# A change to a kernel

A Trainium2 kernel in Tile. Each change is traced through the code before it is run; then its result is given, and at the end why.

## The inputs

From the reference program:

~~~python
D_MODEL = 1024
BATCH = 1
SEQ = 1024
DEPTH = 1
D_MIX = D_MODEL
D_CONV = D_MIX // 2
CONV_GROUPS = 8
D_GLA = D_MIX - D_CONV
GLA_HEADS = 4
HEAD_V = D_GLA // GLA_HEADS
HEAD_K = HEAD_V // 2
D_GLA_K = GLA_HEADS * HEAD_K
GATE_RANK = 16
GATE_NORMALIZER = 16.0
CHUNK = 64
D_FF = 2816
CONV_WIDTH = 3
EPS = 1e-6
SPLIT_SIZES = (D_CONV, D_CONV, D_CONV,
               D_GLA_K, D_GLA_K, D_GLA, D_GLA,
               GATE_RANK, GATE_RANK)
D_IN = sum(SPLIT_SIZES)
N_MIXERS = 2
RMS_EPS = 1e-6
MLA_HEADS = 8
QK_NOPE_DIM = 128
QK_ROPE_DIM = 64
V_HEAD_DIM = 128
Q_LORA_RANK = 384
KV_LORA_RANK = 256
ROPE_THETA = 10000.0
Q_BLOCK = 128
MLA_WIDTH = MLA_HEADS * V_HEAD_DIM
MLA_QK_DIM = QK_NOPE_DIM + QK_ROPE_DIM
MLA_IN_WIDTH = Q_LORA_RANK + KV_LORA_RANK + QK_ROPE_DIM + MLA_WIDTH
HYENA_WIDTH = D_MODEL
HYENA_ORDER = 2
SHORT_CONV = 3
POS_EMB_DIM = 33
POS_BANDS = (POS_EMB_DIM - 1) // 2
FILTER_HIDDEN = 64
N_DIRS = 2
DECAY_TARGET = 1e-2
FAST_DECAY_PCT = 0.3
def setup_inputs(seed=0):
    out = dict(first_inputs(seed))
    for name, value in second_inputs(seed + 1).items():
        if name != "x":
            out[name + "_2"] = value
    return out
def setup_inputs(seed=0):
    import zlib
    import numpy as np
    out = dict(_drawn_inputs(seed))
    spreads = {}
    factors = {'gate_bias_fwd': 4.613,
     'gate_bias_bwd': 4.299,
     'l0_norm_2': 8.0,
     'l0_q_norm_2': 8.0,
     'l0_kv_norm_2': 8.0,
     'final_norm_2': 5.9}
    for name, (base, spread) in spreads.items():
        noise = np.random.default_rng([zlib.crc32(name.encode()), seed]).standard_normal(out[name].shape)
        drawn = base * np.exp(spread * noise) if base else spread * noise
        out[name] = jnp.asarray(drawn.astype(out[name].dtype))
    for name, factor in factors.items():
        out[name] = (out[name] * factor).astype(out[name].dtype)
    return out
~~~

## The kernel

This version passes the check below.

~~~python
import math
from contextlib import ExitStack
import concourse.bass as bass
import concourse.tile as tile
from concourse import mybir
from concourse.masks import make_identity
from concourse._compat import with_exitstack
F32 = mybir.dt.float32
F32R = mybir.dt.float32r
I32 = mybir.dt.int32
AF = mybir.ActivationFunctionType
ALU = mybir.AluOpType
AX = mybir.AxisListType
PSUM = bass.MemoryType.PSUM
DRAM = bass.MemoryType.DRAM
P = 128
L = 1024
D = 1024
NB = L // P
KT = D // P
D_CONV = 512
GLA_HEADS = 4
DK = 64
DV = 128
CHUNK = 64
NCH = L // CHUNK
D_FF = 2816
FF_T = D_FF // P
EPS = 1e-6
HEADS = 8
NOPE = 128
ROPE = 64
VD = 128
Q_RANK = 384
KV_RANK = 256
QT = Q_RANK // P
KVT = KV_RANK // P
SCALE = (NOPE + ROPE) ** -0.5
OFF_GB, OFF_GC, OFF_GV = 0, 512, 1024
OFF_Q, OFF_K, OFF_V, OFF_GO, OFF_LR = 1536, 1792, 2048, 2560, 3072
UNITS = ((0, 1, 2), (3, 4, 5), (6, 7))
class Block:
    def __init__(self, tc, a):
        self.tc, self.nc, self.a = tc, tc.nc, a
    def pool(self, ctx, name, bufs=1, **kw):
        return ctx.enter_context(self.tc.tile_pool(name=name, bufs=bufs, reuse_waits="tile", **kw))
    def psum(self, name="ps"):
        return self.ps.tile([P, 1024], F32, tag="ps", name=name)
    def bank(self, tag, name, bufs=None):
        return self.ps.tile([P, 512], F32, tag=tag, name=name, bufs=bufs)
    def split(self, src, hi, lo, scale=None):
        nc = self.nc
        if scale is None:
            return (nc.scalar.copy(hi, src).ins,
                    nc.vector.tensor_tensor(lo, src, hi.bitcast(F32), ALU.subtract).ins)
        else:
            nc.scalar.activation(hi, src, AF.Copy, scale=scale)
            nc.vector.scalar_tensor_tensor(lo, src, scale, hi.bitcast(F32), ALU.mult, ALU.subtract)
    def mm3(self, out, lh, ll, rh, rl, start, stop):
        mm = self.nc.tensor.matmul
        mm(out, lh, rh, start=start, stop=False)
        mm(out, lh, rl, start=False, stop=False)
        mm(out, ll, rh, start=False, stop=stop)
    def mean(self, ss, n, more=None, w=1):
        nc = self.nc
        ms = self.small.tile([P, 8], F32, tag="ms", name="ms")
        if more is None:
            nc.vector.tensor_scalar(ms[:, :w], ss, 1.0 / n, EPS, ALU.mult, ALU.add)
        else:
            nc.vector.scalar_tensor_tensor(ms[:, :w], ss, 1.0 / n, more[:, :w], ALU.mult, ALU.add)
        return ms
    def power(self, ms, w=1):
        r = self.small.tile([P, 8], F32, tag="rstd", name="rstd")
        self.nc.gpsimd.tensor_tensor(r[:, :w], ms[:, :w], self.mhalf[:, :w], ALU.pow)
        return r
    def rstd(self, ss, n, w=1):
        return self.power(self.mean(ss, n, w=w), w)
    def sumsq(self, src, junk):
        ss = self.small.tile([P, 1], F32, tag="ss", name="ss")
        self.nc.scalar.activation(junk, src, AF.Square, accum_out=ss)
        return ss
    def rows(self, *srcs):
        held = []
        def get():
            held.extend(self.row(s) for s in srcs if len(held) < len(srcs))
            return held
        return get
    def row(self, src, tag="grow", bufs=2):
        g = self.pp.tile([P, src.shape[-1]], F32, tag=tag, name="grow", bufs=bufs)
        self.nc.sync.dma_start(g, src.partition_broadcast(P))
        return g
    def weight(self, src, kt, m, view=None, out=None):
        nc = self.nc
        v = lambda t: t[:, :kt * m].rearrange("p (k m) -> p k m", k=kt)
        raw = v(self.wp.tile([P, 1024], F32, tag="wr", name="wr"))
        if view is None:
            nc.sync.dma_start(raw, src.rearrange("(k p) m -> p k m", p=P))
        else:
            for k in range(kt):
                nc.sync.dma_start(view(raw[:, k]), src[k])
        hi, lo = out or [v(self.wp.tile([P, 1024], F32R, tag=tag, name=tag)) for tag in ("wh", "wl")]
        self.split(raw, hi, lo)
        return hi, lo
    def cm_half(self, ps, w, j, m=P):
        for k in range(KT):
            self.mm3(ps[:m], w[0][:, k], w[1][:, k], self.xh[j][:, k], self.xl[j][:, k], k == 0, k == KT - 1)
    def chan_major(self, src, m=P):
        w = self.weight(src, KT, m)
        ps = self.psum("ps_cm")
        for j in range(2):
            self.cm_half(ps[:, j * 512:(j + 1) * 512], w, j, m)
        return ps
    def norm(self, xb, g, hn):
        r = self.rstd(self.sumsq(xb, hn), D)
        return self.nc.vector.scalar_tensor_tensor(hn, xb, r[:, :1], g, ALU.mult, ALU.mult)
    def to_x(self, hn, b):
        ps = self.psum("ps_t")
        for k in range(KT):
            self.nc.tensor.transpose(ps[:, k * P:(k + 1) * P], hn[:, k * P:(k + 1) * P], self.ident)
        s = slice((b % 4) * P, (b % 4 + 1) * P)
        return self.split(ps.rearrange("p (k t) -> p k t", k=KT), self.xh[b // 4][:, :, s], self.xl[b // 4][:, :, s])
    def drain(self, n=None):
        while self.pending and n != 0:
            self.pending.pop(0)()
            n = None if n is None else n - 1
    def stream(self, ks, fetch, mult, post, name):
        seq = [(u, x) for u in range(len(UNITS)) for x in range(len(ks))]
        ahead = 2
        ops = {f: fetch(UNITS[f[0]], ks[f[1]]) for f in seq[:ahead]}
        at = 0
        for u, unit in enumerate(UNITS):
            x = 0
            while x < len(ks):
                n = ahead if x == 0 else 1
                for f in seq[at + ahead:at + ahead + n]:
                    if f not in ops:
                        ops[f] = fetch(UNITS[f[0]], ks[f[1]])
                if x == 0:
                    self.drain(len(UNITS[u - 1]) if u else 0)
                    ps = [self.psum(name) for _ in unit]
                for i in range(len(unit)):
                    for y in range(x, x + n):
                        mult(ps[i], ops[u, y], i, unit[i], y == 0, y == len(ks) - 1)
                x, at = x + n, at + n
                self.drain(1)
            self.drain()
            steps = [post(b, p_) for b, p_ in zip(unit, ps)]
            self.pending = [f for fs in zip(*steps) for f in fs]
    def outproj(self, act, w, order, post):
        def fetch(unit, k):
            n = len(unit) * P
            raw = self.sp.tile([P, 3 * P], F32, tag="ar", name="ar", bufs=3)[:, :n]
            self.nc.sync.dma_start(raw, act[k * P:(k + 1) * P, unit[0] * P:unit[0] * P + n])
            ah = self.pp.tile([P, 3 * P], F32R, tag="ah", name="ah", bufs=3)
            al = self.pp.tile([P, 3 * P], F32R, tag="al", name="al", bufs=3)
            self.split(raw, ah[:, :n], al[:, :n])
            return (ah, al) + tuple(t[:, 0] for t in w(k))
        def mult(ps, ops, i, b, first, last):
            ah, al, wh, wl = ops
            s = slice(i * P, (i + 1) * P)
            for j in range(2):
                c = slice(j * 512, (j + 1) * 512)
                self.mm3(ps[:, c], ah[:, s], al[:, s], wh[:, c], wl[:, c], first, last)
        self.stream(order, fetch, mult, post, "ps_o")
    def setup(self):
        nc, c, a = self.nc, self.const, self.a
        self.ident = c.tile([P, P], F32, name="ident")
        make_identity(nc, self.ident)
        self.identr = c.tile([P, P], F32R, name="identr")
        nc.vector.tensor_copy(self.identr, self.ident)
        self.mhalf = c.tile([P, 8], F32, name="mhalf")
        nc.vector.memset(self.mhalf, -0.5)
    def columns(self):
        nc, c, a = self.nc, self.const, self.a
        rows = self.pp.tile([P, 2, P], F32, tag="rows", name="rows")
        nc.vector.memset(rows, 0.0)
        nc.sync.dma_start(rows[:88, 0], a["conv_ffn"][0, 0:2].rearrange("w (t p) -> (w t) p", p=P))
        nc.sync.dma_start(rows[88:100, 0], a["conv_a"][0].rearrange("w (t p) -> (w t) p", p=P))
        nc.sync.dma_start(rows[100:104, 0, :DK], a["gate_bias_fwd"].rearrange("o (h p) -> (o h) p", p=DK))
        nc.sync.dma_start(rows[100:104, 0, DK:], a["gate_bias_bwd"].rearrange("o (h p) -> (o h) p", p=DK))
        nc.sync.dma_start(rows[104:105, 0], a["gla_head_norm"])
        nc.sync.dma_start(rows[:44, 1], a["conv_ffn"][0, 2:3].rearrange("w (t p) -> (w t) p", p=P))
        ps = self.psum("ps_cols")
        for i in range(2):
            nc.tensor.transpose(ps[:, i * P:(i + 1) * P], rows[:, i], self.ident)
        cols = c.tile([P, 2 * P], F32, name="cols")
        nc.vector.tensor_copy(cols, ps[:, :2 * P])
        cf = lambda w, t: cols[:, w * 44 + t:w * 44 + t + 1] if w < 2 else cols[:, P + t:P + t + 1]
        self.conv_ffn = cf
        self.conv_a = lambda w, t: cols[:, 88 + w * 4 + t:88 + w * 4 + t + 1]
        self.gate_bias = lambda h: cols[:, 100 + h:101 + h]
        self.head_norm = cols[:, 104:105]
    def mixer_in(self):
        nc, tc, a = self.nc, self.tc, self.a
        with ExitStack() as ctx:
            pp = self.pp = self.pool(ctx, "p0")
            self.ps = self.pool(ctx, "ps0", bufs=2, space=PSUM)
            xs, hs = {}, {}
            def load(b):
                xs[b] = pp.tile([P, D], F32, tag="xb", name="xb", bufs=4)
                nc.sync.dma_start(xs[b], a["x"][0, b * P:(b + 1) * P])
            def norm(b):
                hs[b] = pp.tile([P, D], F32, tag="hn", name="hn", bufs=2)
                return self.norm(xs[b], g, hs[b])
            load(0)
            wv = pp.tile([P, KT, 512], F32, name="wv")
            wvh = pp.tile([P, KT, 512], F32R, name="wvh")
            wvl = pp.tile([P, KT, 512], F32R, name="wvl")
            src = a["w_in"][0].rearrange("(k p) c -> p k c", p=P)[:, :, OFF_V:OFF_V + 512]
            g = self.row(a["norm_mix_pre"][0], bufs=1)
            for k in range(0, KT, 2):
                nc.sync.dma_start(wv[:, k:k + 2], src[:, k:k + 2])
            load(1)
            after = norm(0).ins,
            for n in range(2):
                with ExitStack() as c:
                    for i in after:
                        c.enter_context(tc.issue_after(i))
                    for k in range(n * 4, n * 4 + 4):
                        self.split(wv[:, k], wvh[:, k], wvl[:, k])
                if n == 0:
                    after = self.to_x(hs[0], 0)
            for b in range(NB):
                if b + 2 < NB:
                    load(b + 2)
                if b + 1 < NB:
                    norm(b + 1)
                    self.to_x(hs[b + 1], b + 1)
                ps = self.bank("v", "ps_v")
                s = slice((b % 4) * P, (b % 4 + 1) * P)
                for k in range(KT):
                    self.mm3(ps, self.xh[b // 4][:, k, s], self.xl[b // 4][:, k, s], wvh[:, k], wvl[:, k], k == 0, k == KT - 1)
                nc.scalar.copy(self.vt[:, b], ps)
            self.columns()
    def mixer(self):
        nc, tc, a = self.nc, self.tc, self.a
        w_in = a["w_in"][0]
        vt = self.vt
        with ExitStack() as ctx:
            pp = self.pp = self.pool(ctx, "p1")
            self.ps = self.pool(ctx, "ps1", bufs=3, space=PSUM)
            def gbank(name):
                return self.ps.tile([P, 512], F32, tag="g", name=name, bufs=5)
            def halves(off, m=P):
                w = self.weight(w_in[:, off:off + m], KT, m)
                for j in range(2):
                    ps = self.bank("cm", "ps_cm")
                    self.cm_half(ps, w, j, m)
                    yield j, slice(j * 512, (j + 1) * 512), ps
            lr3 = pp.tile([96, L], F32R, tag="lr3", name="lr3")
            raw = self.wp.tile([P, 1024], F32, tag="wr", name="wr")[:, :KT * 32].rearrange("p (k m) -> p k m", k=KT)
            nc.sync.dma_start(raw, w_in[:, OFF_LR:OFF_LR + 32].rearrange("(k p) m -> p k m", p=P))
            whl = self.wp.tile([P, 1024], F32R, tag="wh", name="wh")[:, :KT * 64].rearrange("p (k m) -> p k m", k=KT)
            self.split(raw, whl[:, :, :32], whl[:, :, 32:])
            for j in range(2):
                c = slice(j * 512, (j + 1) * 512)
                ps = self.bank("cm", "ps_cm")
                for k in range(KT):
                    for x in (self.xh, self.xl):
                        nc.tensor.matmul(ps[:64], whl[:, k], x[j][:, k], start=x is self.xh and k == 0,
                                         stop=x is self.xl and k == KT - 1)
                lr = pp.tile([32, 512], F32, tag="sc", name="lr", bufs=2)
                nc.scalar.copy(lr, ps[32:64])
                nc.vector.tensor_tensor(lr, ps[:32], lr, ALU.add)
                nc.scalar.copy(lr3[0:32, c], lr)
                nc.vector.tensor_tensor(lr3[32:64, c], lr, lr3[0:32, c].bitcast(F32), ALU.subtract)
                nc.scalar.copy(lr3[64:96, c], lr)
            graw = pp.tile([32, 512], F32, tag="sc", name="graw", bufs=2)
            nc.vector.memset(graw, 0.0)
            gv = graw.rearrange("r (h e d) -> r h e d", h=GLA_HEADS, e=2)
            nc.sync.dma_start(gv[0:16, :, 0], a["gate_up_fwd"][0].rearrange("r (h d) -> r h d", h=GLA_HEADS))
            nc.sync.dma_start(gv[16:32, :, 1], a["gate_up_bwd"][0].rearrange("r (h d) -> r h d", h=GLA_HEADS))
            g3 = pp.tile([96, 512], F32R, tag="g3", name="g3")
            nc.scalar.copy(g3[0:32], graw)
            nc.scalar.copy(g3[32:64], graw)
            nc.vector.tensor_tensor(g3[64:96], graw, g3[0:32].bitcast(F32), ALU.subtract)
            ones = pp.tile([P, 2, CHUNK], F32, name="ones")
            nc.gpsimd.memset(ones, 1.0)
            for e, sgn in enumerate((1, -1)):
                for r in (slice(0, 64), slice(64, P)):
                    nc.gpsimd.affine_select(out=ones[r, e], in_=ones[r, e], pattern=[[sgn, CHUNK]], compare_op=ALU.is_ge,
                                            fill=0.0, base=0, channel_multiplier=-sgn)
            mask = pp.tile([P, 2, CHUNK], I32, name="mask")
            nc.vector.tensor_copy(mask, ones)
            smask = pp.tile([P, NCH, CHUNK], F32, name="smask")
            nc.vector.memset(smask, 1.0)
            nc.vector.memset(smask[:64, :, 0:1], 0.0)
            nc.vector.memset(smask[64:, :, CHUNK - 1:CHUNK], 0.0)
            sm = smask.rearrange("p c i -> p (c i)")
            sz = pp.tile([P, 2, 4, CHUNK], F32, name="sz")
            nc.gpsimd.memset(sz, 0.0)
            dd = {}
            def evac(nm, t, off, func, scale=1.0):
                d = dd[nm, t] = self.dram.tile([P, L], F32, name=f"{nm}d{t}")
                for j, c, ps in halves(off + t * P):
                    ev = pp.tile([P, 512], F32, tag="ev", name="ev", bufs=2)
                    nc.scalar.activation(ev, ps, func, scale=scale)
                    nc.sync.dma_start(d[:, c], ev)
            def qk(t):
                evac("q", t, OFF_Q, AF.Copy, DK ** -0.5)
                evac("k", t, OFF_K, AF.Copy)
            def conv(t):
                gc = pp.tile([P, L], F32, tag="cv", name="cv")
                for j, c, ps in halves(OFF_GC + t * P):
                    nc.scalar.copy(gc[:, c], ps)
                for j, c, ps in halves(OFF_GV + t * P):
                    nc.vector.tensor_tensor(gc[:, c], ps, gc[:, c], ALU.mult)
                acc = pp.tile([P, L], F32, tag="ca", name="ca")
                nc.scalar.activation(acc, gc, AF.Copy, scale=self.conv_a(1, t))
                nc.vector.scalar_tensor_tensor(acc[:, 1:], gc[:, :-1], self.conv_a(0, t), acc[:, 1:], ALU.mult, ALU.add)
                nc.vector.scalar_tensor_tensor(acc[:, :-1], gc[:, 1:], self.conv_a(2, t), acc[:, :-1], ALU.mult, ALU.add)
                for j, c, ps in halves(OFF_GB + t * P):
                    ev = pp.tile([P, 512], F32, tag="ev", name="ev", bufs=2)
                    nc.vector.tensor_tensor(ev, ps, acc[:, c], ALU.mult)
                    nc.sync.dma_start(self.y1[t * P:(t + 1) * P, c], ev)
            c3 = lambda t: t.rearrange("p (c i) -> p c i", c=NCH)
            half = [slice(0, 512), slice(512, 1024)]
            def front(h):
                t1 = pp.tile([P, L], F32, tag="t1", name="t1")
                la = pp.tile([P, L], F32, tag="la", name="la")
                for c in half:
                    ps = gbank("ps_g")
                    nc.tensor.matmul(ps, g3[:, h * P:(h + 1) * P], lr3[:, c], start=True, stop=True)
                    nc.scalar.activation(t1[:, c], ps, AF.Abs, bias=self.gate_bias(h))
                    nc.vector.tensor_scalar(la[:, c], ps, self.gate_bias(h), 0.0, ALU.add, ALU.min)
                nc.scalar.activation(t1, t1, AF.Exp, scale=-1.0)
                nc.scalar.activation(t1, t1, AF.Ln, bias=1.0)
                nc.vector.tensor_tensor(la, la, t1, ALU.subtract)
                cum = pp.tile([P, L], F32, tag="t1", name="cum")
                nc.vector.tensor_tensor_scan(cum[:64], sm[:64], la[:64], 0.0, ALU.mult, ALU.add)
                nc.vector.tensor_tensor_scan(cum[64:, ::-1], sm[64:, ::-1], la[64:, ::-1], 0.0, ALU.mult, ALU.add)
                e1 = pp.tile([P, L], F32, tag="e1", name="e1", bufs=2)
                e2 = pp.tile([P, L], F32, tag="e2", name="e2")
                e3 = pp.tile([P, L], F32, tag="la", name="e3")
                dec = self.small.tile([P, NCH], F32, tag="dec", name="dec", bufs=2)
                cc = c3(cum)
                lf, lb = cc[:64, :, CHUNK - 1:CHUNK], cc[64:, :, 0:1]
                iv = 1.0 / 16.0
                nc.vector.tensor_tensor(c3(e3)[:64], lf.to_broadcast([64, NCH, CHUNK]), cc[:64], ALU.subtract)
                nc.vector.tensor_tensor(c3(e3)[64:], lb.to_broadcast([64, NCH, CHUNK]), cc[64:], ALU.subtract)
                nc.scalar.activation(e3, e3, AF.Exp, scale=iv)
                nc.scalar.activation(e2, cum, AF.Exp, scale=-iv)
                nc.scalar.activation(e1, cum, AF.Exp, scale=iv)
                nc.scalar.activation(dec[:64].rearrange("p (c o) -> p c o", o=1), lf, AF.Exp, scale=iv)
                nc.scalar.activation(dec[64:].rearrange("p (c o) -> p c o", o=1), lb, AF.Exp, scale=iv)
                qk2 = []
                r = slice((h % 2) * 64, (h % 2 + 1) * 64)
                for nm in ("q", "k"):
                    t = pp.tile([P, L], F32, tag=nm + "2", name=nm + "2")
                    nc.sync.dma_start(t[:64], dd[nm, h // 2][r])
                    nc.sync.dma_start(t[64:], dd[nm, h // 2][r])
                    qk2.append(t)
                q2, k2 = qk2
                nc.vector.tensor_tensor(e3, e3, k2, ALU.mult)
                nc.vector.tensor_tensor(e2, e2, k2, ALU.mult)
                nc.vector.tensor_tensor(e1, e1, q2, ALU.mult)
                return e1, e2, e3, dec
            def states(h, qin, kin, kout, dec):
                hv = slice(h * DV, (h + 1) * DV)
                kt = pp.tile([P, NB, P], F32, tag="kt", name="kt")
                kv = pp.tile([P, NCH, DV], F32, tag="kv", name="kv")
                kv4 = kv.rearrange("p (b e) d -> p b e d", e=2)
                for g in (0, 1):
                    ps = gbank("ps_kt")
                    for b in range(4):
                        nc.tensor.transpose(ps[:, b * P:(b + 1) * P], kout[:, (g * 4 + b) * P:(g * 4 + b + 1) * P], self.ident)
                    nc.scalar.copy(kt[:, g * 4:g * 4 + 4].rearrange("p b d -> p (b d)"), ps)
                sc = []
                for g in (0, 1):
                    pkv = [gbank("ps_kv") for _ in range(2)]
                    for b in range(4):
                        for e in (0, 1):
                            r = slice(e * 64, (e + 1) * 64)
                            nc.tensor.matmul(pkv[e][:, b * DV:(b + 1) * DV], kt[r, g * 4 + b], vt[r, g * 4 + b, hv], start=True, stop=True)
                    for e in (0, 1):
                        nc.scalar.copy(kv4[:, g * 4:g * 4 + 4, e], pkv[e].rearrange("p (b d) -> p b d", b=4))
                    for e in (0, 1):
                        ps = gbank("ps_s")[:, :4 * CHUNK].rearrange("p (b i) -> p b i", b=4)
                        r = slice(e * 64, (e + 1) * 64)
                        for c in range(8):
                            s = slice((g * 8 + c) * CHUNK, (g * 8 + c + 1) * CHUNK)
                            nc.tensor.matmul(ps[(c % 2) * 64:(c % 2 + 1) * 64, c // 2], kin[r, s], qin[r, s], start=True, stop=True)
                        nc.vector.copy_predicated(sz[:, e], mask[:, e:e + 1].to_broadcast([P, 4, CHUNK]), ps)
                    t = pp.tile([P, 4, CHUNK], F32, tag="sc", name="sc", bufs=2)
                    nc.vector.tensor_tensor(t, sz[:, 0], sz[:, 1], ALU.add)
                    sc.append(t)
                st = pp.tile([P, NCH, DV], F32, tag="st", name="st")
                nc.gpsimd.memset(st[:64, 0], 0.0)
                nc.gpsimd.memset(st[64:, NCH - 1], 0.0)
                for i in range(NCH - 1):
                    for lo, c, n in ((0, i, i + 1), (64, NCH - 1 - i, NCH - 2 - i)):
                        r = slice(lo, lo + 64)
                        nc.vector.scalar_tensor_tensor(st[r, n], st[r, c], dec[r, c:c + 1], kv[r, c], ALU.mult, ALU.add)
                return sc, st
            def outputs(h, qin, sc, st):
                hv = slice(h * DV, (h + 1) * DV)
                on = pp.tile([P, NB, DV], F32, tag="kt", name="on")
                for g in (0, 1):
                    po = gbank("ps_og")
                    for i in range(8):
                        r = slice((i % 2) * 64, (i % 2 + 1) * 64)
                        nc.tensor.matmul(po[r, (i // 2) * DV:(i // 2 + 1) * DV], sc[g][r, i // 2], vt[r, g * 4 + i // 2, hv],
                                         start=i < 2, stop=False, skip_group_check=True)
                    for i in range(8):
                        r, c = slice((i % 2) * 64, (i % 2 + 1) * 64), g * 8 + i
                        nc.tensor.matmul(po[r, (i // 2) * DV:(i // 2 + 1) * DV], qin[:, c * CHUNK:(c + 1) * CHUNK], st[:, c],
                                         start=False, stop=True, skip_group_check=True)
                    o = on[:, g * 4:g * 4 + 4]
                    nc.scalar.activation(o.rearrange("p b d -> p (b d)"), po, AF.Square)
                    ss = self.small.tile([P, 4], F32, tag="ss8", name="ss8", bufs=2)
                    nc.vector.reduce_sum(ss, o, axis=AX.X)
                    r4 = self.rstd(ss, DV, 4)
                    nc.vector.tensor_tensor(o, po.rearrange("p (b d) -> p b d", b=4),
                                            r4[:, :4].rearrange("p (b o) -> p b o", o=1).to_broadcast([P, 4, DV]), ALU.mult)
                for g in (0, 1):
                    ps = gbank("ps_ot")
                    for b in range(4):
                        nc.tensor.transpose(ps[:, b * P:(b + 1) * P], on[:, g * 4 + b], self.ident)
                    c = half[g]
                    sg = pp.tile([P, 512], F32, tag="sg", name="sg", bufs=1)
                    nc.sync.dma_start(sg, dd["go", h][:, c])
                    nc.vector.scalar_tensor_tensor(sg, ps, self.head_norm, sg, ALU.mult, ALU.mult)
                    nc.sync.dma_start(self.y1[D_CONV + h * P:D_CONV + (h + 1) * P, c], sg)
            go = lambda t: evac("go", t, OFF_GO, AF.Silu)
            qk(0)
            f = front(0)
            qk(1)
            go(0)
            go(1)
            go(2)
            go(3)
            for h in range(GLA_HEADS):
                with tc.high_priority():
                    sc, st = states(h, *f)
                    qin = f[0]
                    if h + 1 < GLA_HEADS:
                        f = front(h + 1)
                    outputs(h, qin, sc, st)
                conv(h)
    def residual(self, b, ps, x_in, x_out, rows):
        nc = self.nc
        g_post, g_pre = rows()
        t = self.tp.tile([P, D], F32, tag="t", name="t", bufs=3)
        xr = self.pp.tile([P, D], F32, tag="xr", name="xr", bufs=3)
        def scale():
            nc.sync.dma_start(xr, x_in[b * P:(b + 1) * P])
            r = self.rstd(self.sumsq(ps, t), D)
            nc.vector.scalar_tensor_tensor(t, ps, r[:, :1], g_post, ALU.mult, ALU.mult)
        def add():
            nc.vector.tensor_tensor(xr, t, xr, ALU.add)
            nc.sync.dma_start(x_out[b * P:(b + 1) * P], xr)
            self.norm(xr, g_pre, t)
        return scale, add, lambda: self.to_x(t, b)
    def conv_mlp(self):
        nc, a = self.nc, self.a
        w_up = a["w_up"][0]
        for i in range(FF_T):
            tiles = (i, FF_T + i)
            ws, pss = [], []
            for t in tiles:
                ws.append(self.weight(w_up[:, t * P:(t + 1) * P], KT, P))
                if i:
                    pss.append(self.psum("ps_cm"))
                    for j in range(2):
                        self.cm_half(pss[-1][:, j * 512:(j + 1) * 512], ws[-1], j)
            if not i:
                self.drain(2)
                pss = [self.psum("ps_cm") for _ in tiles]
                for j in range(2):
                    for w, ps in zip(ws, pss):
                        self.cm_half(ps[:, j * 512:(j + 1) * 512], w, j)
                    self.drain()
            acc = []
            for t, ps in zip(tiles, pss):
                y = self.pp.tile([P, L], F32, tag="yc", name="yc", bufs=6)
                nc.scalar.activation(y, ps, AF.Copy, scale=self.conv_ffn(1, t))
                nc.vector.scalar_tensor_tensor(y[:, 1:], ps[:, :-1], self.conv_ffn(0, t), y[:, 1:], ALU.mult, ALU.add)
                nc.vector.scalar_tensor_tensor(y[:, :-1], ps[:, 1:], self.conv_ffn(2, t), y[:, :-1], ALU.mult, ALU.add)
                acc.append(y)
            nc.scalar.activation(acc[0], acc[0], AF.Silu)
            nc.vector.tensor_tensor(acc[1], acc[0], acc[1], ALU.mult)
            nc.sync.dma_start(self.gd[i * P:(i + 1) * P], acc[1])
    def rope(self, x1, x2, o1, o2, cos, sin, tmp):
        tt = self.nc.vector.tensor_tensor
        tt(o1, x1, cos, ALU.mult)
        tt(tmp, x2, sin, ALU.mult)
        tt(o1, o1, tmp, ALU.subtract)
        tt(o2, x1, sin, ALU.mult)
        tt(tmp, x2, cos, ALU.mult)
        tt(o2, o2, tmp, ALU.add)
    def mla_in(self):
        nc, a, pp = self.nc, self.a, self.pp
        w = a["l0_w_in_2"]
        gq = self.row(a["l0_q_norm_2"], tag="gq", bufs=1)
        gkv = self.row(a["l0_kv_norm_2"], tag="gkv", bufs=1)
        cos = pp.tile([P, NB, 32], F32, name="cos")
        sin = pp.tile([P, NB, 32], F32, name="sin")
        nc.sync.dma_start(cos, a["cos"].rearrange("(b p) f -> p b f", p=P))
        nc.sync.dma_start(sin, a["sin"].rearrange("(b p) f -> p b f", p=P))
        ch, cl = self.ch, self.cl
        W = Q_RANK + KV_RANK + ROPE
        NC = QT + KVT
        def post(b, p_):
            kv = p_[:, 512:512 + KV_RANK]
            pe = p_[:, 512 + KV_RANK:512 + KV_RANK + ROPE]
            cn = pp.tile([P, NC * P + P], F32, tag="cn", name="cn", bufs=3)
            def norms():
                r1 = self.rstd(self.sumsq(p_[:, :Q_RANK], cn[:, :Q_RANK]), Q_RANK)
                r2 = self.rstd(self.sumsq(kv, cn[:, Q_RANK:NC * P]), KV_RANK)
                ro = cn[:, NC * P:]
                tmp = pp.tile([P, 32], F32, tag="rt", name="rt", bufs=2)
                self.rope(pe[:, :32], pe[:, 32:], ro[:, :32], ro[:, 32:64], cos[:, b], sin[:, b], tmp)
                nc.vector.tensor_copy(ro[:, 64:], ro[:, :64])
                nc.vector.scalar_tensor_tensor(cn[:, :Q_RANK], p_[:, :Q_RANK], r1[:, :1], gq, ALU.mult, ALU.mult)
                nc.vector.scalar_tensor_tensor(cn[:, Q_RANK:NC * P], kv, r2[:, :1], gkv, ALU.mult, ALU.mult)
            def turn():
                pt = self.psum("ps_ct")
                for k in range(NC + 1):
                    nc.tensor.transpose(pt[:, k * P:(k + 1) * P], cn[:, k * P:(k + 1) * P], self.ident)
                bs = slice(b * P, (b + 1) * P)
                self.split(pt[:, :NC * P].rearrange("p (k t) -> p k t", k=NC), ch[:, :, bs], cl[:, :, bs])
                self.split(pt[:, NC * P:(NC + 1) * P], self.ka[:, bs], self.kb[:, bs])
            return norms, turn
        def mult(ps, ops, i, b, first, last):
            s = slice((b % 4) * P, (b % 4 + 1) * P)
            k, wh, wl = ops
            lh, ll = self.xh[b // 4][:, k, s], self.xl[b // 4][:, k, s]
            self.mm3(ps[:, :Q_RANK], lh, ll, wh[:, 0, :Q_RANK], wl[:, 0, :Q_RANK], first, last)
            self.mm3(ps[:, 512:512 + W - Q_RANK], lh, ll, wh[:, 0, Q_RANK:], wl[:, 0, Q_RANK:], first, last)
        self.stream(list(range(KT)), lambda unit, k: (k,) + self.weight(w[k * P:(k + 1) * P, :W], 1, W), mult, post, "ps_c")
        def gate(t):
            ps = self.chan_major(w[:, W + t * P:W + (t + 1) * P])
            ev = pp.tile([P, L], F32, tag="evg", name="evg", bufs=2)
            nc.scalar.activation(ev, ps, AF.Silu)
            nc.sync.dma_start(self.sgd[t], ev)
        uq = a["l0_w_uq_2"].rearrange("(k p) (h e) -> k p h e", p=P, h=HEADS)
        def q_pe(g, u):
            if u == 0:
                self.wpe = self.weight([uq[k, :, g * 4:g * 4 + 4, NOPE:] for k in range(QT)], QT, 256,
                                       lambda t: t.rearrange("p (h e) -> p h e", h=4))
            wh, wl = self.wpe
            ps = self.psum("ps_tk")
            for i in range(4):
                s = slice((u * 4 + i) * P, (u * 4 + i + 1) * P)
                for k in range(QT):
                    self.mm3(ps[:, i * 256:(i + 1) * 256], ch[:, k, s], cl[:, k, s], wh[:, k], wl[:, k], k == 0, k == QT - 1)
            x = ps.rearrange("p (b h e) -> p b h e", b=4, h=4)
            rp = pp.tile([P, 4, 4, ROPE], F32, tag="rp", name="rp")
            tmp = pp.tile([P, 4, 4, 32], F32, tag="rpt", name="rpt")
            bc = lambda t: t[:, u * 4:u * 4 + 4].rearrange("p b (o f) -> p b o f", o=1).to_broadcast([P, 4, 4, 32])
            self.rope(x[..., :32], x[..., 32:], rp[..., :32], rp[..., 32:], bc(cos), bc(sin), tmp)
            hl = pp.tile([P, 16, 2, ROPE], F32R, tag="hl", name="hl")
            self.split(rp.rearrange("p b h e -> p (b h) e"), hl[:, :, 0], hl[:, :, 1], SCALE)
            def turn(h2):
                pt = self.ps.tile([P, 1024], F32R, tag="ps", name="ps_pt")
                for h in range(2):
                    for i in range(4):
                        nc.tensor.transpose(pt[:, (h * 4 + i) * P:(h * 4 + i + 1) * P],
                                            hl[:, i * 4 + h2 * 2 + h].rearrange("p e d -> p (e d)"), self.identr)
                ev = pp.tile([P, 1024], F32, tag="evg", name="evp", bufs=2)
                nc.scalar.copy(ev, pt.bitcast(F32))
                for h in range(2):
                    nc.sync.dma_start(self.qpd[g * 4 + h2 * 2 + h][:, u * 512:(u + 1) * 512], ev[:, h * 512:(h + 1) * 512])
            return [lambda: turn(0), lambda: turn(1)]
        gate(0)
        self.drain(2)
        gate(1)
        self.drain()
        for i in range(4):
            self.pending = q_pe(i // 2, i % 2)
            gate(2 + i)
            self.drain()
        gate(6)
        gate(7)
    def attention(self):
        nc, pp, a = self.nc, self.pp, self.a
        heads, scores, units, vs = {}, {}, {}, {}
        wuq, wukv = a["l0_w_uq_2"], a["l0_w_ukv_2"]
        ukv = wukv.rearrange("(k p) (h e) -> k p h e", p=P, h=HEADS)
        ch, cl = self.ch, self.cl
        def prepare(h, alloc):
            q = [pp.tile([P, 2, 512], F32R, tag="q", name="q", bufs=3) for _ in range(2)]
            k = pp.tile([P, 2, L], F32R, tag="k", name="k", bufs=2)
            qp = pp.tile([P, L], F32R, tag="qp", name="qp", bufs=2)
            nc.gpsimd.dma_start(qp, self.qpd[h])
            if h % 2 == 0:
                for x in range(2):
                    vs[h + x] = pp.tile([P, 2, NB, VD], F32R, tag="v", name="v", bufs=3)
            heads[h] = q, k, qp, vs[h], [None, None]
            w = {}
            def proj(nm, src, k0, kn, j, scale, out):
                if j == 0:
                    w[nm] = self.weight(src, kn, P)
                ps = alloc()
                for x in range(kn):
                    c = slice(j * 512, (j + 1) * 512)
                    self.mm3(ps, w[nm][0][:, x], w[nm][1][:, x], ch[:, k0 + x, c], cl[:, k0 + x, c], x == 0, x == kn - 1)
                self.split(ps, out[:, 0], out[:, 1], scale)
            def values(u):
                if u == 0:
                    w["v"] = self.weight([ukv[x, :, h:h + 2, NOPE:] for x in range(KVT)], KVT, 256,
                                         lambda t: t.rearrange("p (h e) -> p h e", h=2))
                ps = alloc()
                for i in range(2):
                    s = slice((u * 2 + i) * P, (u * 2 + i + 1) * P)
                    for x in range(KVT):
                        self.mm3(ps[:, i * 256:(i + 1) * 256], ch[:, QT + x, s], cl[:, QT + x, s], w["v"][0][:, x], w["v"][1][:, x],
                                 x == 0, x == KVT - 1)
                p4 = ps.rearrange("p (b h e) -> p h b e", b=2, h=2)
                for x in range(2):
                    self.split(p4[:, x], vs[h + x][:, 0, u * 2:u * 2 + 2], vs[h + x][:, 1, u * 2:u * 2 + 2])
            wq = wuq[:, h * (NOPE + ROPE):h * (NOPE + ROPE) + NOPE]
            wk = wukv[:, h * (NOPE + VD):h * (NOPE + VD) + NOPE]
            kc = lambda j: k[:, :, j * 512:(j + 1) * 512]
            steps = [lambda: proj("k", wk, QT, KVT, 0, None, kc(0)), lambda: proj("k", wk, QT, KVT, 1, None, kc(1)),
                     lambda: proj("q", wq, 0, QT, 0, SCALE, q[0]), lambda: proj("q", wq, 0, QT, 1, SCALE, q[1])]
            if h % 2 == 0:
                steps += [lambda u=u: values(u) for u in range(4)]
            return steps
        def score(g):
            h, b = divmod(g, NB)
            q, k, qp = heads[h][:3]
            q, s, sl = q[b // 4], slice(b * P, (b + 1) * P), slice((b % 4) * P, (b % 4 + 1) * P)
            ps = self.psum("ps_s")
            for j in range(2):
                c = slice(j * 512, (j + 1) * 512)
                nc.tensor.matmul(ps[:, c], q[:, 0, sl], k[:, 0, c], start=True, stop=False)
                nc.tensor.matmul(ps[:, c], q[:, 0, sl], k[:, 1, c], start=False, stop=False)
                nc.tensor.matmul(ps[:, c], q[:, 1, sl], k[:, 0, c], start=False, stop=False)
                nc.tensor.matmul(ps[:, c], qp[:, s], self.ka[:, c], start=False, stop=False)
                nc.tensor.matmul(ps[:, c], qp[:, s], self.kb[:, c], start=False, stop=True)
            nm = self.small.tile([P, 1], F32, tag="nm", name="nm")
            nc.vector.reduce_max(nm, ps, axis=AX.X, negate=True)
            e = pp.tile([P, L], F32, tag="e", name="e", bufs=3)
            sm = self.small.tile([P, 1], F32, tag="sm", name="sm")
            nc.scalar.activation(e, ps, AF.Exp, bias=nm, accum_out=sm)
            rs = self.small.tile([P, 1], F32, tag="rs", name="rs")
            nc.vector.reciprocal(rs, sm)
            nc.gpsimd.tensor_scalar(e, e, rs, 1.0, ALU.mult, ALU.mult)
            scores[g] = e
        def probs(g):
            e = scores.pop(g)
            u, i = divmod(g, 2)
            if i == 0:
                units[u] = (pp.tile([P, NB, 256], F32R, tag="pth", name="pth", bufs=3),
                            pp.tile([P, NB, 256], F32R, tag="ptl", name="ptl", bufs=2))
            pt = self.psum("ps_pt")
            for kt in range(NB):
                nc.tensor.transpose(pt[:, kt * P:(kt + 1) * P], e[:, kt * P:(kt + 1) * P], self.ident)
            s = slice(i * P, (i + 1) * P)
            self.split(pt.rearrange("p (k t) -> p k t", k=NB), units[u][0][:, :, s], units[u][1][:, :, s])
        def values(u):
            h, w = divmod(u, 4)
            v, sg = heads[h][3:]
            j = w // 2
            c = slice(j * 512, (j + 1) * 512)
            if w % 2 == 0:
                heads[h, "po"] = self.ps.tile([P, 512], F32, tag="po", name="po", bufs=1)
                sg[j] = pp.tile([P, 512], F32, tag="sg", name="sg", bufs=2)
                nc.sync.dma_start(sg[j], self.sgd[h][:, c])
            po = heads[h, "po"]
            pth, ptl = units.pop(u)
            o = po[:, (w % 2) * 256:(w % 2 + 1) * 256]
            for x, r in ((0, pth), (1, pth), (0, ptl)):
                for kt in range(NB):
                    nc.tensor.matmul(o, v[:, x, kt], r[:, kt], start=r is pth and x + kt == 0, stop=r is ptl and kt == NB - 1)
            if w % 2:
                nc.vector.tensor_tensor(sg[j], po, sg[j], ALU.mult)
                nc.sync.dma_start(self.y2[j][h * P:(h + 1) * P], sg[j])
        def spread(h):
            st = prepare(h, pj)
            k0, k1, q0, q1 = st[:4]
            v = st[4:] or [None] * 4
            return [k0, k1, q0, v[0], q1, v[1], v[2], v[3]]
        pj = lambda: self.ps.tile([P, 512], F32, tag="pj", name="ps_pj", bufs=1)
        wide = lambda: self.psum("ps_pj")[:, :512]
        slots = [pj, wide, wide, wide] * 2
        for f in prepare(0, lambda: slots.pop(0)()):
            f()
        n = HEADS * NB
        score(0)
        score(1)
        for g in range(n):
            h, b = divmod(g, NB)
            if b == 0:
                if h + 1 < HEADS:
                    steps = spread(h + 1)
                else:
                    wh, wl = self.c_tiles()
                    steps = [lambda k=k: self.w_out(k, wh[:, k:k + 1], wl[:, k:k + 1]) for k in range(QT + KVT)]
                    steps = [lambda: self.act(0, 0), lambda: self.act(1, 0)] + steps + [None]
            if g + 2 < n:
                score(g + 2)
            probs(g)
            if g == n - 2:
                self.first = pj()
                self.out_mm(self.first, 0, 0, range(3))
            if g == n - 1:
                self.out_mm(self.first, 0, 0, range(3, QT + KVT))
            if g % 2 == 0 and g >= 2:
                values(g // 2 - 1)
            if steps[b]:
                steps[b]()
            if g == n - 2:
                self.act(0, 1)
                self.act(1, 1)
        values(n // 2 - 1)
    def w_out(self, k, hi, lo):
        self.weight(self.a["l0_w_out_2"][k * P:(k + 1) * P], 1, D, out=(hi, lo))
        self.wo[k] = hi[:, 0], lo[:, 0]
    def act(self, b, part=None):
        src = self.y2[b // 4][:, b % 4 * P:(b % 4 + 1) * P].rearrange("(k p) t -> p k t", p=P)
        if not part:
            self.acts[b] = [self.wp.tile([P, KT, P], dt, tag=tag, name=tag) for tag, dt in (("wr", F32), ("wh", F32R), ("wl", F32R))]
        k = slice(None) if part is None else (slice(0, KT - 1), slice(KT - 1, KT))[part]
        raw, hi, lo = [t[:, k] for t in self.acts[b]]
        self.nc.sync.dma_start(raw, src[:, k])
        self.split(raw, hi, lo)
    def out_mm(self, ps, b, j, ks):
        c = slice(j * 512, (j + 1) * 512)
        for k in ks:
            hi, lo = [t[:, k] for t in self.acts[b][1:]]
            self.mm3(ps, hi, lo, self.wo[k][0][:, c], self.wo[k][1][:, c], k == 0, k == KT - 1)
    def final(self, ctx, psb):
        nc, a, pp = self.nc, self.a, self.pp
        for k in range(QT + KVT, KT):
            self.w_out(k, *[pp.tile([P, 1, D], F32R, name=f"w{x}{k}") for x in "hl"])
        g = self.row(a["final_norm_2"], bufs=1)
        for b in range(NB):
            if b + 2 < NB:
                self.act(b + 2)
            xr = pp.tile([P, D], F32, tag="xr", name="xr", bufs=3)
            nc.sync.dma_start(xr, self.x2[b * P:(b + 1) * P])
            t = pp.tile([P, D], F32, tag="t", name="t", bufs=2)
            ms = None
            for j in range(2):
                c = slice(j * 512, (j + 1) * 512)
                ps = self.bank("ob", "ps_o", 8) if b else (self.first if j == 0 else self.psum("ps_o")[:, :512])
                self.out_mm(ps, b, j, range(KT) if b + j else range(QT + KVT, KT))
                nc.vector.tensor_tensor(xr[:, c], ps, xr[:, c], ALU.add)
                ss = self.sumsq(xr[:, c], t[:, c])
                ms = self.mean(ss, D, ms)
                nc.vector.tensor_tensor(xr[:, c], xr[:, c], g[:, c], ALU.mult)
            r = self.power(ms)
            for j in range(2):
                c = slice(j * 512, (j + 1) * 512)
                if j == 0:
                    nc.scalar.activation(t[:, c], xr[:, c], AF.Copy, scale=r[:, :1])
                else:
                    nc.vector.tensor_scalar(t[:, c], xr[:, c], r[:, :1], None, ALU.mult)
                nc.sync.dma_start(a["out"][0, b * P:(b + 1) * P, c], t[:, c])
            if not b:
                psb.close()
                self.ps = self.pool(ctx, "psC", space=PSUM)
    def run(self):
        a = self.a
        self.pending, self.acts, self.wo = [], {}, {}
        with ExitStack() as top:
            self.const = self.pool(top, "const")
            self.small = self.pool(top, "small", bufs=4)
            self.wp = self.pool(top, "wp", bufs=3)
            self.dram = top.enter_context(self.tc.tile_pool(name="dram", bufs=1, space=DRAM))
            dt = lambda shape, name: self.dram.tile(shape, F32, name=name)
            self.y1 = dt([D, L], "y1")
            self.y2 = [dt([D, 512], f"y2{j}") for j in range(2)]
            self.x1, self.x2 = dt([L, D], "x1"), dt([L, D], "x2")
            self.gd = dt([D_FF, L], "gd")
            self.sgd = [dt([P, L], f"sgd{h}") for h in range(HEADS)]
            self.qpd = [dt([P, L], f"qpd{h}") for h in range(HEADS)]
            self.setup()
            xs = ExitStack()
            xp = self.pool(xs, "xp", side="right")
            self.xh = [xp.tile([P, KT, 512], F32R, name=f"xh{j}") for j in range(2)]
            self.xl = [xp.tile([P, KT, 512], F32R, name=f"xl{j}") for j in range(2)]
            self.sp = self.pool(xs, "sp", side="right")
            with ExitStack() as s1:
                self.vt = self.pool(s1, "vt").tile([P, NB, 512], F32, name="vt")
                self.mixer_in()
                self.mixer()
            psa = ExitStack()
            self.ps = self.pool(psa, "psA", bufs=4, space=PSUM)
            self.tp = self.pool(xs, "tp", side="right")
            with ExitStack() as s1:
                self.pp = self.pool(s1, "p3")
                g12 = self.rows(a["norm_mix_post"][0], a["norm_ffn_pre"][0])
                self.outproj(self.y1, lambda k: self.weight(a["w_out"][0, k * P:(k + 1) * P], 1, D), [4, 5, 6, 7, 0, 1, 2, 3],
                             lambda b, ps: self.residual(b, ps, a["x"][0], self.x1, g12))
                self.drain(2)
                self.conv_mlp()
                g34 = self.rows(a["norm_ffn_post"][0], a["l0_norm_2"])
                self.outproj(self.gd, lambda k: self.weight(a["w_down"][0, k * P:(k + 1) * P], 1, D), list(range(FF_T)),
                             lambda b, ps: self.residual(b, ps, self.x1, self.x2, g34))
                self.drain(2)
                self.drain(2)
            with ExitStack() as s0:
                cp = self.pool(s0, "cp")
                self.c_tiles = lambda: [cp.tile([P, QT + KVT, L], F32R, tag=x, name=x) for x in ("ch", "cl")]
                self.ch, self.cl = self.c_tiles()
                self.ka = cp.tile([P, L], F32R, name="ka")
                self.kb = cp.tile([P, L], F32R, name="kb")
                with ExitStack() as s1:
                    self.pp = self.pool(s1, "p7")
                    self.mla_in()
                psa.close()
                xs.close()
                psb = ExitStack()
                self.ps = self.pool(psb, "psB", bufs=3, space=PSUM)
                with ExitStack() as s1:
                    self.pp = self.pool(s1, "p8")
                    self.attention()
                with ExitStack() as s1:
                    self.pp = self.pool(s1, "p9")
                    self.final(s1, psb)
def block_kernel(tc, *args):
    Block(tc, dict(zip(_INS + ["cos", "sin", "out"], args))).run()
_INS = ["x", "norm_mix_pre", "norm_mix_post", "norm_ffn_pre", "norm_ffn_post", "w_in", "conv_a", "gate_up_fwd",
        "gate_bias_fwd", "gate_up_bwd", "gate_bias_bwd", "gla_head_norm", "w_out", "w_up", "conv_ffn", "w_down",
        "l0_norm_2", "l0_w_in_2", "l0_q_norm_2", "l0_w_uq_2", "l0_kv_norm_2", "l0_w_ukv_2", "l0_w_out_2", "final_norm_2"]
_OUTS = [((1, 1024, 1024), "float32")]
def kernel(**inputs):
    import numpy as _np
    import concourse.bacc as _bacc
    import concourse.tile as _tile
    from concourse import mybir as _mybir
    from concourse.bass_utils import run_bass_kernel_spmd as _run
    nc = _bacc.Bacc("TRN2", target_bir_lowering=False, num_devices=1)
    arrays, args = {}, []
    def given(name, a):
        arrays[name] = a
        args.append(nc.dram_tensor(name, a.shape, _mybir.dt.from_np(a.dtype), kind="ExternalInput").ap())
    for name in _INS:
        given(f"in_{name}_dram", _np.ascontiguousarray(inputs[name]))
    inv = 1.0 / (_np.float32(10000.0) ** (_np.arange(0, ROPE, 2, dtype=_np.float32) / _np.float32(ROPE)))
    ang = (_np.arange(L, dtype=_np.float32)[:, None] * inv[None, :].astype(_np.float32)).astype(_np.float32)
    given("cos_dram", _np.cos(ang).astype(_np.float32))
    given("sin_dram", _np.sin(ang).astype(_np.float32))
    for i, (shape, dtype) in enumerate(_OUTS):
        dt = _mybir.dt.from_np(_np.dtype(dtype))
        args.append(nc.dram_tensor(f"out_{i}_dram", shape, dt, kind="ExternalOutput").ap())
    with _tile.TileContext(nc) as tc:
        block_kernel(tc, *args)
    r = _run(nc, [arrays], core_ids=[0])
    got = tuple(r.results[0][f"out_{i}_dram"] for i in range(len(_OUTS)))
    return got[0]
~~~

## The check

Each version is built for the chip and then run in the instruction-level simulator with its race detector on. The run must end, and the outputs must be finite and agree with the reference within bounds. A version can fail by a data race, a semaphore race, a deadlock, NaN or inf, wrong values, a read of memory that it has not written, or a refusal by the build. The simulator fills memory that was never written with NaN and refuses most reads of bytes that still belong to an earlier tile. Tile gives a tile its slot at its first write; tiles of one tag take their slots in the order in which the code first writes them, while other ready work may be reordered; a deadlock over slots is found when the kernel is built. The race detector takes semaphore waits and drains, with what follows from them, as order. Queue order serves between TensorE's matmuls and transposes, except in the row-tile case below; on another engine it does not order a compute instruction's write after an earlier compute instruction's read, whatever the distance. It also counts as data races, when nothing orders them, two engines on one PSUM bank and 32-partition quadrant, reads included; two matmuls from different row tiles of one tiling mode into one bank and quadrant; and two Pool instructions in which different Q7 cores both read or both write the same 16 partitions, the cores being counted from each operand's start partition. A wait on an engine's compute instruction covers its earlier compute instructions. Most reads of SBUF or PSUM bytes last written under another tensor's name are refused, padding included.

## Change 1, to the kernel above

~~~diff
--- before.py
+++ after.py
@@ -151,8 +151,8 @@
             n = len(unit) * P
             raw = self.sp.tile([P, 3 * P], F32, tag="ar", name="ar", bufs=3)[:, :n]
             self.nc.sync.dma_start(raw, act[k * P:(k + 1) * P, unit[0] * P:unit[0] * P + n])
-            ah = self.pp.tile([P, 3 * P], F32R, tag="ah", name="ah", bufs=3)
-            al = self.pp.tile([P, 3 * P], F32R, tag="al", name="al", bufs=3)
+            ah = self.sp.tile([P, 3 * P], F32R, tag="ah", name="ah", bufs=2)
+            al = self.sp.tile([P, 3 * P], F32R, tag="al", name="al", bufs=2)
             self.split(raw, ah[:, :n], al[:, :n])
             return (ah, al) + tuple(t[:, 0] for t in w(k))
         def mult(ps, ops, i, b, first, last):
@@ -259,13 +259,13 @@
                     for x in (self.xh, self.xl):
                         nc.tensor.matmul(ps[:64], whl[:, k], x[j][:, k], start=x is self.xh and k == 0,
                                          stop=x is self.xl and k == KT - 1)
-                lr = pp.tile([32, 512], F32, tag="sc", name="lr", bufs=2)
+                lr = pp.tile([32, 512], F32, tag="ev", name="lr", bufs=2)
                 nc.scalar.copy(lr, ps[32:64])
                 nc.vector.tensor_tensor(lr, ps[:32], lr, ALU.add)
                 nc.scalar.copy(lr3[0:32, c], lr)
                 nc.vector.tensor_tensor(lr3[32:64, c], lr, lr3[0:32, c].bitcast(F32), ALU.subtract)
                 nc.scalar.copy(lr3[64:96, c], lr)
-            graw = pp.tile([32, 512], F32, tag="sc", name="graw", bufs=2)
+            graw = pp.tile([32, 512], F32, tag="ev", name="graw", bufs=2)
             nc.vector.memset(graw, 0.0)
             gv = graw.rearrange("r (h e d) -> r h e d", h=GLA_HEADS, e=2)
             nc.sync.dma_start(gv[0:16, :, 0], a["gate_up_fwd"][0].rearrange("r (h d) -> r h d", h=GLA_HEADS))
@@ -503,7 +503,7 @@
         def post(b, p_):
             kv = p_[:, 512:512 + KV_RANK]
             pe = p_[:, 512 + KV_RANK:512 + KV_RANK + ROPE]
-            cn = pp.tile([P, NC * P + P], F32, tag="cn", name="cn", bufs=3)
+            cn = pp.tile([P, NC * P + P], F32, tag="cn", name="cn", bufs=2)
             def norms():
                 r1 = self.rstd(self.sumsq(p_[:, :Q_RANK], cn[:, :Q_RANK]), Q_RANK)
                 r2 = self.rstd(self.sumsq(kv, cn[:, Q_RANK:NC * P]), KV_RANK)
~~~

### Trace

1. Hunks in order.
 - `outproj.fetch`: `ah`/`al` move from `self.pp` (p3) to `self.sp`, tags `ah`, `al`, 3 slots to 2, [P,384] F32R, 1536 bytes each.
 - `mixer`: `lr` [32,512] goes from tag `sc` to `ev`, 2 slots.
 - `mixer`: `graw` likewise.
 - `mla_in.post`: `cn` [P,768] F32, 3072 bytes, 3 slots to 2.

2. Space, since `sp` lives from before `mixer_in` until `xs.close()`. `sp` becomes 4608 + 6144 = 10752 bytes. Held throughout: `xh`/`xl` 65536, `wp` 36864, const 2080, small about 960.
 - p1 with `sc` now 2 × 1024 sums to 78848. With `vt` 16384 the total is 211424.
 - p0 also sums to 78848: xb 16384, hn 8192, wv/wvh/wvl 49152, grow 4096, rows 1024. Same total, 211424.
 - p7: gq 1536, gkv 1024, cos and sin 2048, cn 6144, rt 256, evg 8192, rp 4096, rpt 2048, hl 8192 = 33536. With cp 49152, tp 12288 and the held pools: 211168.
 
 The Trainium skill's SBUF page gives about 208 KiB usable, 212992 bytes. All three fit, by about 1,400 bytes at the least.

3. `ah` with 2 slots: does the prefetch lock up? At x = 0, n = 2 and four fetches are written before the first `mult`. The third `ah` first-writes only after the `mult` calls on operand 0, for all i, have read the first. Those matmuls need operands 0 and 1, both in slots, and `ps` slots. In unit 1, ps[1] and ps[2] need `scale` of rows 0 and 1, which use `t`, `xr` and small tiles, never `ah`. Matmuls can therefore be issued while the third split waits. With `wp` at 3 slots, the fourth weight waits the same way on the first one's matmuls. In the last unit n = 256, and `s` reads columns up to 256 only. No cycle here.

4. `lr`, `graw` in `ev`: the order is lr0, lr1, graw, then the `evac` tiles. graw takes lr0's slot after its last read, `nc.scalar.copy(lr3[64:96, c], lr)`, which depends on nothing later. lr is written whole by `nc.scalar.copy(lr, ps[32:64])` and graw by the memset, so no stale bytes are read. Closed.

5. `cn` with 2 slots: is a third one live before the first is released? `post` returns `norms, turn`, and `self.pending = [f for fs in zip(*steps) for f in fs]` orders unit 0 as norms0, norms1, norms2, turn0, turn1, turn2. norms2 first-writes the third `cn` in `self.sumsq(p_[:, :Q_RANK], cn[:, :Q_RANK])`. The slot frees only when turn0's transposes have read the first `cn`. Being later in the code is not fatal in itself, since other ready work may be reordered. The question is whether turn0 can become ready.

6. turn0 writes `pt = self.psum("ps_ct")`, tag `ps`, 4 slots of two banks. Unit 0 holds p0, p1, p2. The last two `to_x` calls left pending from `outproj` use the fourth slot in turn and release it. Unit 1 at x = 0 runs `self.drain(len(UNITS[u - 1]) if u else 0)`, which is norms0 to norms2, then `ps = [self.psum(name) for _ in unit]`, then the multiplications for i = 0, 1, 2. Only after these does `self.drain(1)` write turn0. First writes in tag `ps` are therefore:
 - ps[0] of unit 1: the fourth slot.
 - ps[1]: the slot of p0, after norms0.
 - ps[2]: the slot of p1, after norms1.
 - turn0's `pt`: next in order.

7. Which slot can `pt` get? Unit 1's three are held until their own norms, which come later in the code and also need `cn` slots. Only p2 remains. It is released after norms2's reads of `p_`, and norms2 waits for the first `cn`. That waits for turn0's transposes, which wait for `pt`. The cycle is norms2 → cn0 → turn0 → pt → p2 → norms2.

8. Does reordering break it? First writes within a tag keep code order, so `pt` cannot precede ps[0] to ps[2] and take the fourth slot. turn1, which would free the second `cn`, comes behind turn0's `pt` in the same tag. Nothing else releases `ps` or `cn`. With three `cn` slots, norms2 ran without turn0, p2 was freed, and `pt` followed.

9. Weighing: the space sums close, the `ev` tiles close, and `ah` closes on matmuls that need nothing from the blocked fetch. The `cn` cycle holds on every schedule and should be found when slots are assigned at build, before any simulation. Forecast: a deadlock over slots in `mla_in`, between tags `cn` and `ps`, at the start of unit 1.

Verdict before the run: it deadlocks (chance of passing: 3 in 100).

### Result

The version deadlocked.

~~~text
DeadlockException: Deadlock detected!
Tile cn_8655 (needed by I-8713, InstActivation from kernel.py::80) is waiting for a slot of tag 'cn' (without tag= or offset=, a tile's tag is its name) of pool 'p7' (bufs=2); all of that tag's slots are held by cn_8653, cn_8654.
Tile ps_ct_8773 (needed by I-8774, InstMatmult from kernel.py::519) is waiting for a slot of tag 'ps' of pool 'psA' (bufs=4); all of that tag's slots are held by ps_c_8450, ps_c_8734, ps_c_8735, ps_c_8736.
Tile wh_8961 (needed by I-8963, InstTensorCopy from kernel.py::54) is waiting for a slot of tag 'wh' (without tag= or offset=, a tile's tag is its name) of pool 'wp' (bufs=3); all of that tag's slots are held by wh_8904, wh_8928, wh_8955.
Tile wr_9126 (needed by I-9127, InstDMACopy from kernel.py::97) is waiting for a slot of tag 'wr' (without tag= or offset=, a tile's tag is its name) of pool 'wp' (bufs=3); all of that tag's slots are held by wr_8959, wr_9068, wr_9097.
If the tiles on a line above must be live at the same time, raise bufs= for their tag or give some of them another tag.
  line 840, in kernel: with _tile.TileContext(nc) as tc:
~~~

## Trying a fix

Steps 5 to 8 found it: cn_8655 is the third `cn`, barred by cn_8653 and cn_8654; ps_ct_8773 is turn0's `pt`, barred by ps_c_8450 (row 2) and unit 1's three. `cn` needs 3 slots, paid for by one `evg` slot, since 214240 bytes exceed the page's about 208 KiB.

~~~diff
--- before.py
+++ after.py
@@ -504,5 +504,5 @@
             kv = p_[:, 512:512 + KV_RANK]
             pe = p_[:, 512 + KV_RANK:512 + KV_RANK + ROPE]
-            cn = pp.tile([P, NC * P + P], F32, tag="cn", name="cn", bufs=2)
+            cn = pp.tile([P, NC * P + P], F32, tag="cn", name="cn", bufs=3)
             def norms():
                 r1 = self.rstd(self.sumsq(p_[:, :Q_RANK], cn[:, :Q_RANK]), Q_RANK)
@@ -531,5 +531,5 @@
         def gate(t):
             ps = self.chan_major(w[:, W + t * P:W + (t + 1) * P])
-            ev = pp.tile([P, L], F32, tag="evg", name="evg", bufs=2)
+            ev = pp.tile([P, L], F32, tag="evg", name="evg", bufs=1)
             nc.scalar.activation(ev, ps, AF.Silu)
             nc.sync.dma_start(self.sgd[t], ev)
@@ -558,5 +558,5 @@
                         nc.tensor.transpose(pt[:, (h * 4 + i) * P:(h * 4 + i + 1) * P],
                                             hl[:, i * 4 + h2 * 2 + h].rearrange("p e d -> p (e d)"), self.identr)
-                ev = pp.tile([P, 1024], F32, tag="evg", name="evp", bufs=2)
+                ev = pp.tile([P, 1024], F32, tag="evg", name="evp", bufs=1)
                 nc.scalar.copy(ev, pt.bitcast(F32))
                 for h in range(2):
~~~

With a third `cn`, norms2 runs without turn0 and frees the row 2 accumulator for `pt`. The total in p7 becomes 211168 + 3072 - 4096 = 210144 bytes. The single `evg` slot is released by DMAs of the current tile, and its first writes follow the order of the `ps` tiles that feed them, so no new cycle is seen. A fault later in the program, hidden by the deadlock, is the remaining risk and a small one. Chance of passing: 93 in 100.

The patched version passed the check.

The run confirms that the cycle is gone and that `evg` works with one slot; the patched version was not run on a chip. The patch cures the fault. It takes back the change's cut of `cn` and gives up the second `evg` slot, so the next `ev` write waits for the previous tile's DMAs. The kernel before change 1 had `cn` at 3 and `evg` at 2, but with `ah` and `al` outside `sp`. No build shown has those counts together with `ah` and `al` in `sp`, so the need to pay for the third slot rests on the byte sum alone.

## Why change 1 failed

The rule is the check's: tiles of one tag are first written in code order, so a step that needs a later slot cannot overtake the holders written before it. Here `self.pending = [f for fs in zip(*steps) for f in fs]` puts all three `norms` of unit 0 ahead of any `turn`.

Before the change, three `cn` slots matched the three rows of the largest unit.

On a chip. The build stops while the instructions are being ordered, so no program exists and nothing reaches a chip.

The trace in hindsight. The forecast of the trace was right: a deadlock over slots, found at build, between tags `cn` and `ps`. Steps 5 to 8 decided it, and they hold.

The byte sums of step 2 recount to 211424 for `p0` and `p1` and 211168 for `p7`. The doubts over `ah` and `al` at 2 slots and over `lr` and `graw` in tag `ev` are settled by the patched version, which keeps these lines and passed. Which physical slot each accumulator of unit 1 takes, as step 6 lists it, is not printed; the holders named fit it. No second fault showed.

To carry over. When a tag's slots are cut below the number of tiles that a batch of deferred steps fills before any is read, check whether the reading step needs a slot of another tag, such as PSUM, that only the blocked step can release. Then add up the bytes that restoring the slot costs.
